# Hybrid transformer layer: dilated attention, gated linear attention, convolutional gated feed-forward

A Trainium2 kernel in Tile, and a series of changes to it. Each change is traced through the code, then its result is given.

The weights arrive as [128, 2048] slices of `wp`; `piece` loads each, save three left to `piece_in_blocks`, into a `raw` tile and forms an F32R high part `hi` and low part `lo`, either with ScalarE and VectorE in `split` or, for uncut pieces of even index, with an accumulating DMA on `nc.gpsimd`. TensorE multiplies these parts into the four `psm` banks, and the results are evacuated to `blk`, `tmp` and `gbufs` tiles. The stages of attention and of gated linear attention are closures in the list `side`, which `pump` places between the weight pieces and which use the four `psx` banks. Two layer norms and a gated feed-forward in three parts follow, with the output sums in eight `ACC` blocks. All tiles come from tags with fixed slot counts, and the framework's semaphores, derived from the reads and writes of each tile, order the engines and DMAs.

## The inputs

The reference program's inputs, by name, type and shape:

~~~text
x: float32 [1, 256, 2048]
w_in: float32 [1, 2048, 19472]
gla_gate_w: float32 [1, 16, 1024]
gla_gate_b: float32 [1, 1024]
gla_norm_g: float32 [1, 512]
w_proj_a: float32 [1, 1024, 2048]
w_proj_b: float32 [1, 2048, 2048]
w_out: float32 [1, 2048, 2048]
rel_bias: float32 [32, 24]
ln1_g: float32 [1, 2048]
ln1_b: float32 [1, 2048]
ffn_w_gate: float32 [1, 2048, 5632]
ffn_w_up: float32 [1, 2048, 5632]
ffn_conv_w: float32 [1, 3, 5632]
ffn_conv_b: float32 [1, 5632]
ffn_w_down: float32 [1, 5632, 2048]
ln2_g: float32 [1, 2048]
ln2_b: float32 [1, 2048]
~~~

## The kernel

This version passes the check below.

~~~python
import math
from contextlib import ExitStack
import numpy as np
import concourse.bass as bass
import concourse.tile as tile
from concourse import mybir
from concourse._compat import with_exitstack
from concourse.masks import make_identity
F32 = mybir.dt.float32
F32R = mybir.dt.float32r
AF = mybir.ActivationFunctionType
ALU = mybir.AluOpType
AX = mybir.AxisListType
P = 128
S = 256
D = 2048
NH = 8
HD = 128
GH = 4
DFF = 5632
NF = DFF // P
RANK = 16
CH = 64
DILS = (1, 4, 16)
SPAN = 128
NBUCKET = 32
MAXDIST = 2048
EPS = 1e-5
ALPHA = 2.0 ** 0.25
TAU = 16.0
NEG = -1e30
FSPLIT = (20, 20, 4)
C_GQ = 9216
C_GK = C_GQ + 1024
C_GV = C_GK + 1024
C_GR = C_GV + 2048
C_GL = C_GR + 2048
C_MA = C_GL + RANK
C_MB = C_MA + D
P_GB = 0
P_NG = 8
P_L1G = 12
P_L1B = 28
P_CW = 44
P_CB = P_CW + 3 * NF
NPAR = P_CB + NF
@with_exitstack
def hybrid_layer(ctx: ExitStack, tc: tile.TileContext, wp, xt, wgl, gw, par, relb, onehot, ln2, out):
    nc = tc.nc
    cpool = ctx.enter_context(tc.tile_pool(name="cpool", bufs=1))
    wpool = ctx.enter_context(tc.tile_pool(name="wpool", bufs=2))
    bpool = ctx.enter_context(tc.tile_pool(name="bpool", bufs=1))
    tpool = ctx.enter_context(tc.tile_pool(name="tpool", bufs=2))
    psm = ctx.enter_context(tc.tile_pool(name="psm", bufs=4, space=bass.MemoryType.PSUM))
    psx = ctx.enter_context(tc.tile_pool(name="psx", bufs=4, space=bass.MemoryType.PSUM))
    dpool = ctx.enter_context(tc.tile_pool(name="dpool", bufs=1, space=bass.MemoryType.DRAM))
    ACT_LN_EXP = "natural_log_exp_and_others"
    def act_set(name, after):
        with tc.issue_after(after.ins):
            nc.scalar.preload_act_table_set(name)
    loaded = nc.scalar.preload_act_table_set(ACT_LN_EXP)
    n_blk = [0]
    def blk(name, dt=F32):
        n_blk[0] += 1
        return bpool.tile([P, 512], dt, tag="blk", name=f"{name}_{n_blk[0]}", bufs=NBLK)
    def tmp(name, dt=F32):
        n_blk[0] += 1
        return tpool.tile([P, S], dt, tag="tmp", name=f"{name}_{n_blk[0]}", bufs=NTMP)
    def big(name, shape, dt=F32):
        n_blk[0] += 1
        return tpool.tile([P, *shape], dt, tag="big", name=f"{name}_{n_blk[0]}", bufs=4)
    def few(name, n, bufs=4):
        n_blk[0] += 1
        return tpool.tile([P, n], F32, tag=name, name=f"{name}_{n_blk[0]}", bufs=bufs)
    def bank(name):
        n_blk[0] += 1
        return psx.tile([P, 512], F32, tag="psx", name=f"{name}_{n_blk[0]}")
    def mbank(name):
        n_blk[0] += 1
        return psm.tile([P, 512], F32, tag="psm", name=f"{name}_{n_blk[0]}")
    one = cpool.tile([P, 1], F32, name="one")
    nc.vector.memset(one, 1.0)
    eps = cpool.tile([P, 1], F32, name="eps")
    nc.gpsimd.memset(eps, EPS)
    n_piece = [0]
    def split(hi, lo, src, engine=nc.vector):
        nc.scalar.activation(hi, src, AF.Copy)
        engine.tensor_tensor(lo, src, hi.bitcast(F32), op=ALU.subtract)
    def piece_in_blocks(i, on_pool=None):
        ws = []
        if on_pool is not None:
            raws = wpool.tile([P, 2048], F32, tag="raw", name=f"raw_{i}", bufs=3)
            nc.sync.dma_start(raws, wp[i])
        for c in range(4):
            cols = slice(c * 512, (c + 1) * 512)
            if on_pool is None:
                raw = blk("braw")
                nc.sync.dma_start(raw, wp[i, :, cols])
            else:
                raw = raws[:, cols]
            ws.append((blk("bhi", F32R), blk("blo", F32R)))
            split(*ws[-1], raw, nc.gpsimd if c in (on_pool or ()) else nc.vector)
        return ws
    def piece(before=(None,)):
        i = n_piece[0]
        n_piece[0] += 1
        raw = wpool.tile([P, 2048], F32, tag="raw", name=f"raw_{i}", bufs=3)
        hi = wpool.tile([P, 2048], F32R, tag="whi", name=f"whi_{i}", bufs=3)
        lo = wpool.tile([P, 2048], F32R, tag="wlo", name=f"wlo_{i}", bufs=3)
        if len(before) == 1 and i % 2 == 0:
            nc.sync.dma_start(raw, wp[i])
            nc.scalar.activation(hi, raw, AF.Copy)
            nc.scalar.activation(lo, hi.bitcast(F32), AF.Copy, scale=-1.0)
            nc.gpsimd.dma_start(lo, raw if i % 4 else wp[i], accum_op=ALU.add)
            return hi, lo
        n = 2048 // len(before)
        for k, f in enumerate(before):
            if f is not None:
                f()
            c = slice(k * n, (k + 1) * n)
            nc.sync.dma_start(raw[:, c], wp[i, :, c])
            split(hi[:, c], lo[:, c], raw[:, c])
        return hi, lo
    side = []
    def pump(n=1):
        for _ in range(n):
            if side:
                side.pop(0)()
    def drain():
        while side:
            side.pop(0)()
    def xtiles(name):
        return [bpool.tile([P, 4, 512], F32R, tag="xhl", name=f"{name}_{j}", bufs=4) for j in range(4)]
    X = xtiles("x")
    def load_x(j):
        def f():
            xr = blk("xraw")
            nc.sync.dma_start(xr, xt[:, j * 512 : (j + 1) * 512])
            k = slice(2 * (j % 2), 2 * (j % 2) + 2)
            xv = xr.rearrange("p (k t) -> p k t", k=2)
            split(X[j // 2][:, k, :S], X[j // 2][:, k, S:], xv)
        return f
    def xkc(xs, kc):
        return xs[kc // 4][:, kc % 4, :]
    def b_tile(name, parts, opnd, nk):
        ps = mbank(name)
        for kc in range(nk):
            hi, lo = parts(kc)
            xo = opnd(kc)
            nc.tensor.matmul(ps, hi, xo, start=(kc == 0), stop=False)
            nc.tensor.matmul(ps[:, S:], lo, xo[:, :S], start=False, stop=(kc == nk - 1))
        return ps
    def b16(name, opnd, cuts=1):
        hi, lo = piece((None,) * cuts)
        sl = lambda kc: (hi[:, kc * P : (kc + 1) * P], lo[:, kc * P : (kc + 1) * P])
        return b_tile(name, sl, opnd, 16)
    def b16_three(names, opnd, second):
        by_cols = lambda hi, lo: lambda kc: [a[:, kc * P : (kc + 1) * P] for a in (hi, lo)]
        ws = [by_cols(*piece((None,) * 4))]
        by_blk = lambda b: lambda kc: [a[:, (kc % 4) * P : (kc % 4 + 1) * P] for a in b[kc // 4]]
        ws.append(by_blk(second))
        ws.append(by_blk(piece_in_blocks(n_piece[0] + 1, (0, 1))))
        n_piece[0] += 2
        pss = [mbank(n) for n in names]
        for kc in range(16):
            xo = opnd(kc)
            for w, ps in zip(ws, pss):
                h, l = w(kc)
                nc.tensor.matmul(ps, h, xo, start=(kc == 0), stop=False)
                nc.tensor.matmul(ps[:, S:], l, xo[:, :S], start=False, stop=(kc == 15))
        return pss
    def evacuate(name, pss):
        out = []
        for ps in pss:
            out.append(blk(name))
            nc.scalar.activation(out[-1], ps, AF.Copy)
        return out
    def b_sum(ps, dst):
        a = tmp("pa")
        nc.scalar.activation(a, ps[:, :S], AF.Copy)
        nc.vector.tensor_tensor(dst, ps[:, S:], a, op=ALU.add)
    def a_part(ps, xo, hi, lo, t, first, last):
        xh = xo[:, t * P : (t + 1) * P]
        xl = xo[:, S + t * P : S + (t + 1) * P]
        nc.tensor.matmul(ps, xh, hi, start=first, stop=False)
        nc.tensor.matmul(ps, xh, lo, start=False, stop=False)
        nc.tensor.matmul(ps, xl, hi, start=False, stop=last)
    def a_chunk(name, opnd, nk, first=None, n_pump=1):
        pss = [mbank(f"{name}_t{t}") for t in range(2)]
        for k0 in range(0, nk, 4):
            hi, lo = piece(first(k0 // 4)) if first else piece()
            for k in range(4):
                kc = k0 + k
                w = slice(k * 512, (k + 1) * 512)
                for t in range(2):
                    a_part(pss[t], opnd(kc), hi[:, w], lo[:, w], t, kc == 0, kc == nk - 1)
            pump(n_pump)
        return pss
    def a_pair_by_half(name, opnd, second):
        hi, lo = piece()
        n_piece[0] += 1
        cols = [slice(k * 512, (k + 1) * 512) for k in range(4)]
        pcs = [[(hi[:, c], lo[:, c]) for c in cols], second]
        pss = [[mbank(f"{name}_t{t}") for t in range(2)] for _ in pcs]
        for t in range(2):
            for ws, ps in zip(pcs, pss):
                for k in range(4):
                    a_part(ps[t], opnd(k), *ws[k], t, k == 0, k == 3)
        return pss
    xop = lambda kc: xkc(X, kc)
    ident = cpool.tile([P, P], F32, name="ident")
    make_identity(nc, ident)
    prm = cpool.tile([P, NPAR], F32, name="prm")
    nc.gpsimd.dma_start(prm, par)
    pc = lambda c: prm[:, c : c + 1]
    ones = cpool.tile([P, P], F32, name="ones")
    nc.gpsimd.memset(ones, 1.0)
    rmask = cpool.tile([P, 512], F32, name="rmask")
    nc.gpsimd.memset(rmask, 1.0)
    nc.gpsimd.memset(rmask.rearrange("p (c t) -> p c t", t=CH)[:, :, 0:1], 0.0)
    gbufs = []
    for i in range(3):
        g = cpool.tile([P, S + 2], F32, name=f"gbuf{i}")
        nc.gpsimd.memset(g[:, 0:2], 0.0)
        gbufs.append(g)
    bvs = dpool.tile([NH, 3, 384], F32, name="bvs")
    bvd = dpool.tile([NH, 3, 32, 384], F32, name="bvd")
    rb = cpool.tile([NBUCKET + 1, 24], F32, name="rb")
    nc.sync.dma_start(rb, relb)
    def distances(g):
        o = blk("oh")[: NBUCKET + 1, :384]
        nc.sync.dma_start(o, onehot[:, g * 384 : (g + 1) * 384])
        def f():
            pb = bank("pbias")
            nc.tensor.matmul(pb[:NH, :384], rb[:, g * NH : (g + 1) * NH], o, start=True, stop=True)
            bv = blk("bv")
            nc.vector.tensor_copy(bv[:NH, :384], pb[:NH, :384])
            nc.sync.dma_start(bvs[:, g], bv[:NH, :384])
        return f
    def copies():
        nc.sync.dma_start(bvd, bvs[:, :, None, :].to_broadcast([NH, 3, 32, 384]))
    side.extend([lambda: None] * 4 + [distances(g) for g in range(3)] + [copies])
    scale = HD ** -0.5
    YA = [None] * NH
    def attend(h, qk, vs, hp, hv):
        st = {}
        def bias():
            T = big("bias", (3, S))
            r = bvd[h]
            for q in range(0, P, 32):
                src = bass.AP(r.tensor, r.offset + 127 - q, [[383, 32], [32 * 384, 3], [1, S]])
                nc.gpsimd.dma_start(T[q : q + 32], src)
            st["T"] = T
        def scores(g):
            def f():
                if not g:
                    st["s"] = blk("s0")[:, :384], big("s1", (768,))
                q, k = qk[g][hp][:, :S], qk[g][hp][:, S:]
                ps = bank("ps")
                for t in range(2):
                    n = (t + 1) * P
                    pt = ps[:, t * P : t * P + n]
                    nc.tensor.matmul(pt, q[:, t * P : (t + 1) * P], k[:, :n], start=True, stop=True)
                    s = st["s"][t][:, g * n : (g + 1) * n]
                    nc.vector.scalar_tensor_tensor(s, pt, scale, st["T"][:, g, S - n :], op0=ALU.mult, op1=ALU.add)
            return f
        def soft(t):
            def f():
                s = st["s"][t]
                nm = few("nm", 1)
                nc.vector.tensor_reduce(nm, s, axis=AX.X, op=ALU.max, negate=True)
                l = few("l", 1)
                nc.scalar.activation(s, s, AF.Exp, bias=nm, accum_out=l)
                rl = few("rl", 1)
                nc.vector.reciprocal(rl, l)
                nc.vector.tensor_scalar_mul(s, s, rl)
            return f
        def turn(g):
            def f():
                pt = bank("ppt")
                s0, s1 = st["s"]
                nc.tensor.transpose(pt[:, 0:P], s0[:, g * P : (g + 1) * P], ident)
                for kt in range(2):
                    c = g * S + kt * P
                    nc.tensor.transpose(pt[:, (kt + 1) * P : (kt + 2) * P], s1[:, c : c + P], ident)
                p = blk("pT")[:, :384]
                nc.scalar.activation(p, pt[:, :384], AF.Copy)
                st["p", g] = p
            return f
        def mix(g):
            def f():
                if not g:
                    st["po"] = bank("po")[:, :S]
                po, p = st["po"], st["p", g]
                v0, v1 = (vs[g][t][:, hv * P : (hv + 1) * P] for t in range(2))
                nc.tensor.matmul(po, v0, p[:, :S], start=(g == 0), stop=False)
                nc.tensor.matmul(po[:, P:], v1, p[:, S:], start=False, stop=(g == 2))
                if g == 2:
                    y = blk("ya", F32R)
                    split(y[:, :S], y[:, S:], po)
                    YA[h] = y
            return f
        return bias, [scores(g) for g in range(3)], [soft(0), soft(1), turn(0), turn(1), mix(0), turn(2), mix(1), mix(2)]
    def both(a, b):
        for x, y in zip(a, b):
            side.extend([x, y])
    for half in range(2):
        vs = []
        for g in range(3):
            starts = None
            if half == 0 and g == 0:
                starts = lambda j: [load_x(2 * j), None, load_x(2 * j + 1), None]
            with tc.issue_after(loaded.ins):
                pss = a_chunk("v", xop, 16, starts, n_pump=1 + half)
            vs.append(evacuate("v", pss))
        for pr in range(2):
            qk = []
            st = [attend(4 * half + 2 * pr + j, qk, vs, j, 2 * pr + j) for j in range(2)]
            for g in range(3):
                two = [blk("qk") for _ in range(2)]
                for which in range(2):
                    for j in range(2):
                        ps = b16("qk", xop)
                        b_sum(ps, two[j][:, which * S : (which + 1) * S])
                        pump()
                qk.append(two)
                if not g:
                    both(st[0][:1], st[1][:1])
                both(st[0][1][g : g + 1], st[1][1][g : g + 1])
            both(st[0][2], st[1][2])
    GK, GQ, GV = [], [], []
    for dst in (GK, GQ):
        for h in range(GH):
            b = blk("gqk")
            for j in range(2):
                ps = b16("gqk", xop)
                b_sum(ps, b[:, j * S : (j + 1) * S])
                pump(2)
            dst.append(b)
    drain()
    glr = tmp("glr")
    nc.gpsimd.dma_start(glr, wgl)
    glh = tmp("glh", F32R)
    gll = tmp("gll", F32R)
    split(glh, gll, glr)
    places = [slice(r, r + RANK) for r in (0, 32, 64)]
    stack = slice(0, 64 + RANK)
    gws = []
    for j in range(2):
        w = blk("gws")
        nc.gpsimd.memset(w[stack], 0.0)
        for r in places:
            nc.gpsimd.dma_start(w[r], gw[:, j * 512 : (j + 1) * 512])
        gws.append(blk("gwp", F32R))
        nc.scalar.activation(gws[j][stack], w[stack], AF.Copy)
        r = places[1]
        nc.vector.tensor_tensor(gws[j][r], w[r], gws[j][r].bitcast(F32), op=ALU.subtract)
    gl = tmp("gl")
    nc.gpsimd.memset(gl[stack], 0.0)
    pg = bank("pgl")
    for kc in range(16):
        w = slice(kc * RANK, (kc + 1) * RANK)
        xo = xop(kc)
        nc.tensor.matmul(pg[:RANK], glh[:, w], xo, start=(kc == 0), stop=False)
        nc.tensor.matmul(pg[:RANK, S:], gll[:, w], xo[:, :S], start=False, stop=(kc == 15))
    nc.scalar.activation(gl[:RANK], pg[:RANK, :S], AF.Copy)
    nc.vector.tensor_tensor(gl[:RANK], pg[:RANK, S:], gl[:RANK], op=ALU.add)
    for r in places[1:]:
        nc.sync.dma_start(gl[r], gl[:RANK])
    glp = tmp("glp", F32R)
    nc.scalar.activation(glp[stack], gl[stack], AF.Copy)
    r = places[2]
    nc.vector.tensor_tensor(glp[r], gl[r], glp[r].bitcast(F32), op=ALU.subtract)
    O = [None] * 8
    def gla(h):
        st = {}
        def gate():
            pz = bank("pz")
            z = blk("gz")
            for j in range(2):
                dt = 2 * h + j
                c = slice(j * S, (j + 1) * S)
                nc.tensor.matmul(pz[:, c], gws[h // 2][stack, (dt % 4) * P : (dt % 4 + 1) * P], glp[stack], start=True, stop=True)
                nc.scalar.activation(z[:, c], pz[:, c], AF.Identity, bias=pc(P_GB + dt))
            a = blk("ga")
            nc.scalar.activation(a, z, AF.Abs)
            nc.scalar.activation(a, a, AF.Exp, scale=-1.0)
            nc.scalar.activation(a, a, AF.Ln, bias=one)
            nc.vector.scalar_tensor_tensor(z, z, 0.0, a, op0=ALU.min, op1=ALU.subtract)
            c = blk("gc")
            nc.vector.tensor_tensor_scan(c, rmask, z, 0.0, op0=ALU.mult, op1=ALU.add)
            st["c"] = c
        def decay():
            c = st["c"]
            e1 = blk("ge1")
            nc.scalar.activation(e1, c, AF.Exp, scale=1.0 / TAU)
            e2 = blk("ga")
            nc.scalar.activation(e2, c, AF.Exp, scale=-1.0 / TAU)
            c4 = c.rearrange("p (n t) -> p n t", t=CH)
            d = blk("gz")
            d4 = d.rearrange("p (n t) -> p n t", t=CH)
            last = c4[:, :, CH - 1 : CH].to_broadcast([P, 8, CH])
            nc.vector.tensor_tensor(d4, last, c4, op=ALU.subtract)
            nc.scalar.activation(d, d, AF.Exp, scale=1.0 / TAU)
            st["e1"], st["e2"], st["e3"] = e1, e2, d
        def keys():
            q, k = GQ[h], GK[h]
            e1, e2, e3 = st["e1"], st["e2"], st["e3"]
            nc.vector.scalar_tensor_tensor(q, q, 256.0 ** -0.5, e1, op0=ALU.mult, op1=ALU.mult)
            xk = [big("xk", (2, 3, 2, CH)) for _ in range(2)]
            grp = lambda g: xk[g // 3][:, :, g % 3]
            v = lambda a: a.rearrange("p (j n t) -> p j n t", j=2, t=CH)
            k4, i4, n4, e14 = v(k), v(e2), v(e3), v(e1)
            tt = lambda o, a, b: nc.vector.tensor_tensor(o, a, b, op=ALU.mult)
            tt(grp(0), k4[:, :, 0:2], i4[:, :, 0:2])
            tt(grp(3), k4[:, :, 2:4], i4[:, :, 2:4])
            nc.scalar.activation(grp(1)[:, :, 1], grp(0)[:, :, 1], AF.Copy)
            nc.scalar.activation(grp(4)[:, :, 1], grp(3)[:, :, 1], AF.Copy)
            tt(grp(1)[:, :, 0], k4[:, :, 0], n4[:, :, 0])
            tt(grp(2)[:, :, 1], k4[:, :, 1], n4[:, :, 1])
            tt(grp(4)[:, :, 0], k4[:, :, 2], n4[:, :, 2])
            l1 = e14[:, :, 1, CH - 1 : CH].to_broadcast([P, 2, CH])
            l2 = e14[:, :, 2, CH - 1 : CH].to_broadcast([P, 2, CH])
            tt(grp(2)[:, :, 0], grp(1)[:, :, 0], l1)
            qx = tmp("qx")
            q4, qx4 = v(q), qx.rearrange("p (j n t) -> p j n t", j=2, t=CH)
            nc.scalar.activation(qx4[:, :, 0], q4[:, :, 2], AF.Copy)
            tt(qx4[:, :, 1], q4[:, :, 3], l2)
            st["qx"] = qx
            st["xk"] = xk
        def att():
            xk, q, qx = st["xk"], GQ[h], st["qx"]
            pa = bank("patt")
            for grp, c, n, col in ((0, 0, 1, 0), (1, 1, 1, 64), (2, 2, 2, 128), (3, 2, 1, 256), (4, 3, 1, 320)):
                for j in range(2):
                    x = qx[:, j * P : (j + 1) * P] if n == 2 else q[:, j * S + c * CH : j * S + (c + 1) * CH]
                    nc.tensor.matmul(
                        pa[:, col : col + n * CH],
                        xk[grp // 3][:, j, grp % 3].rearrange("p a t -> p (a t)"),
                        x, start=(j == 0), stop=(j == 1),
                    )
            a = blk("att")
            nc.scalar.activation(a[:, :384], pa[:, :384], AF.Copy)
            av = a.rearrange("p (b c) -> p b c", b=2)[:, :, :P]
            nc.gpsimd.affine_select(
                av, av, [[0, 2], [1, P]], ALU.is_ge, 0.0, base=0, channel_multiplier=-1
            )
            st["a"] = a
        def outs():
            a = st["a"]
            pos, sqs = [], []
            for pr in range(2):
                po = bank("pgo")
                for j in range(2):
                    e = slice((2 * pr + j) * P, (2 * pr + j + 1) * P)
                    nc.tensor.matmul(po[:, j * S : (j + 1) * S], GV[h][0][:, e], a[:, :S], start=True, stop=False)
                    nc.tensor.matmul(po[:, j * S + P : (j + 1) * S], GV[h][1][:, e], a[:, S:384], start=False, stop=True)
                sq = blk("sq")
                nc.scalar.activation(sq, po, AF.Square)
                pos.append(po)
                sqs.append(sq)
            nc.vector.tensor_tensor(sqs[0], sqs[0], sqs[1], op=ALU.add)
            ss = tmp("pa")
            nc.vector.tensor_tensor(ss, sqs[0][:, :S], sqs[0][:, S:], op=ALU.add)
            pn = bank("pn")
            nc.tensor.matmul(pn[:, :S], ones, ss, start=True, stop=True)
            rs = tmp("rs")
            nc.scalar.activation(rs, pn[:, :S], AF.Ln, scale=1.0 / 512, bias=eps)
            nc.scalar.activation(rs, rs, AF.Exp, scale=-0.5)
            rb2 = rs[:, None, :].to_broadcast([P, 2, S])
            for pr in range(2):
                o = blk("o")
                nc.vector.tensor_tensor(
                    o.rearrange("p (j t) -> p j t", j=2), pos[pr].rearrange("p (j t) -> p j t", j=2), rb2, op=ALU.mult
                )
                O[2 * h + pr] = o
        return [gate, decay, keys, att], outs
    for h in range(GH):
        stages, o = gla(h)
        side.extend(stages)
        GV.append(evacuate("gv", a_chunk("gv", xop, 16, n_pump=2)))
        side.append(o)
    drain()
    YP = []
    yop = lambda kc: YA[kc]
    for i in range(8):
        hi, lo = piece()
        b = blk("yp")
        for j in range(2):
            sl = lambda kc, j=j: (
                hi[:, kc * S + j * P : kc * S + (j + 1) * P],
                lo[:, kc * S + j * P : kc * S + (j + 1) * P],
            )
            ps = b_tile("yp", sl, yop, 8)
            b_sum(ps, b[:, j * S : (j + 1) * S])
        YP.append(b)
    OB = []
    for e in range(16):
        ps = b16("gr", xop)
        g = tmp("gr")
        b_sum(ps, g)
        sg = tmp("sg")
        nc.scalar.activation(sg, g, AF.Sigmoid)
        nc.vector.scalar_tensor_tensor(sg, sg, pc(P_NG + e % 4), g, op0=ALU.mult, op1=ALU.mult)
        j = slice((e % 2) * S, (e % 2 + 1) * S)
        nc.vector.tensor_tensor(sg, sg, O[e // 2][:, j], op=ALU.mult)
        o = blk("ob", F32R)
        split(o[:, :S], o[:, S:], sg)
        OB.append(o)
    YH = []
    oop = lambda kc: OB[kc]
    for d in range(16):
        j = slice((d % 2) * S, (d % 2 + 1) * S)
        y = tmp("y")
        for br in range(2):
            ps = b16("m", xop)
            m = tmp("gr")
            b_sum(ps, m)
            sg = tmp("sg")
            gated = nc.scalar.activation(sg, m, AF.Sigmoid)
            if br == 0:
                nc.vector.tensor_tensor(y, sg, YP[d // 2][:, j], op=ALU.mult)
            else:
                pb = b16("pb", oop)
                yb = tmp("yb")
                b_sum(pb, yb)
                nc.vector.tensor_tensor(yb, yb, sg, op=ALU.mult)
                nc.vector.tensor_tensor(y, y, yb, op=ALU.add)
        o = blk("yh", F32R)
        split(o[:, :S], o[:, S:], y)
        YH.append(o)
    act_set(ACT_LN_EXP, gated)
    R = []
    s1 = blk("s12")
    cen = tmp("cen")
    hop = lambda kc: YH[kc]
    r_of = lambda d: R[d // 2][:, (d % 2) * S : (d % 2 + 1) * S]
    def residual(d):
        if d % 2 == 0:
            R.append(blk("r"))
        xo = xop(d)
        r = r_of(d)
        nc.gpsimd.tensor_tensor(r, xo[:, :S].bitcast(F32), xo[:, S:].bitcast(F32), op=ALU.add)
        if d:
            nc.vector.scalar_tensor_tensor(r, r, ALPHA, cen, op0=ALU.mult, op1=ALU.subtract)
    for d in range(16):
        if d == 8:
            up0 = piece_in_blocks(n_piece[0] + 9)
        if d == 0:
            residual(0)
        r = r_of(d)
        ps = b16("wo", hop, 4 if d == 15 else 1)
        if d == 0:
            nc.vector.scalar_tensor_tensor(r, r, ALPHA, ps[:, :S], op0=ALU.mult, op1=ALU.add)
            nc.vector.tensor_tensor(r, r, ps[:, S:], op=ALU.add)
            pm = bank("pcen")
            nc.tensor.matmul(pm[:, :S], ones, r, start=True, stop=True)
            nc.scalar.activation(cen, pm[:, :S], AF.Copy, scale=1.0 / P)
            nc.vector.tensor_tensor(r, r, cen, op=ALU.subtract)
            nc.vector.tensor_copy(s1[:, :S], r)
            nc.scalar.activation(s1[:, S:], r, AF.Square)
            residual(1)
            residual(2)
            continue
        if d < 14:
            residual(d + 2)
        nc.vector.tensor_tensor(r, r, ps[:, :S], op=ALU.add)
        nc.vector.tensor_tensor(r, r, ps[:, S:], op=ALU.add)
        sq = tmp("sg")
        nc.scalar.activation(sq, r, AF.Square)
        if d < 15:
            nc.gpsimd.tensor_tensor(s1[:, :S], s1[:, :S], r, op=ALU.add)
            nc.gpsimd.tensor_tensor(s1[:, S:], s1[:, S:], sq, op=ALU.add)
    pn = [bank("pln") for _ in range(2)]
    for p, c in zip(pn, (0, S)):
        nc.tensor.matmul(p[:, :S], ones, s1[:, c : c + S], start=True, stop=False)
    nc.tensor.matmul(pn[0][:, :S], ones, r, start=False, stop=True)
    summed = nc.tensor.matmul(pn[1][:, :S], ones, sq, start=False, stop=True)
    m2 = tmp("m2")
    nc.scalar.activation(m2, pn[0][:, :S], AF.Square, scale=1.0 / D)
    mu = tmp("mu")
    nc.scalar.activation(mu, pn[0][:, :S], AF.Copy, scale=1.0 / D)
    nc.vector.scalar_tensor_tensor(m2, pn[1][:, :S], 1.0 / D, m2, op0=ALU.mult, op1=ALU.subtract)
    nc.scalar.activation(m2, m2, AF.Ln, bias=eps)
    nc.scalar.activation(m2, m2, AF.Exp, scale=-0.5)
    keep = bank("keep")
    with tc.issue_after(summed.ins):
        for _ in range(4):
            nc.tensor.matmul(keep, ones, s1, start=True, stop=True)
    X1 = xtiles("x1")
    for d in range(16):
        (nc.vector if d < 4 else nc.gpsimd).tensor_tensor(r_of(d), r_of(d), mu, op=ALU.subtract)
    for d in range(16):
        r, hi, lo = r_of(d), X1[d // 4][:, d % 4, :S], X1[d // 4][:, d % 4, S:]
        b = pc(P_L1B + d)
        nc.vector.scalar_tensor_tensor(r, r, pc(P_L1G + d), m2, op0=ALU.mult, op1=ALU.mult)
        main = nc.scalar.activation(hi, r, AF.Identity, bias=b)
        if d == 11:
            held = main
        nc.vector.scalar_tensor_tensor(lo, r, b, hi.bitcast(F32), op0=ALU.add, op1=ALU.subtract)
    for d in range(16):
        nc.scalar.activation(r_of(d), r_of(d), AF.Identity, bias=pc(P_L1B + d))
    ACC = [[blk("acc") for _ in range(4)] for _ in range(2)]
    def back(n, t):
        def f():
            pt = bank("pback")
            for j in range(4):
                d = 4 * n + j
                src = R[d // 2][:, (d % 2) * S + t * P : (d % 2) * S + (t + 1) * P]
                nc.tensor.transpose(pt[:, j * P : (j + 1) * P], src, ident)
            nc.scalar.activation(ACC[t][n], pt, AF.Copy, scale=ALPHA)
        return f
    side.extend(back(n, t) for n in range(4) for t in range(2))
    G2, B2 = [], []
    f0 = 0
    x1op = lambda kc: xkc(X1, kc)
    stats = [tpool.tile([P, 4, 6], F32, tag=f"st{t}", name=f"st{t}", bufs=1) for t in range(2)]
    for part, nf in enumerate(FSPLIT):
        last = part == len(FSPLIT) - 1
        H = []
        if last:
            for which, dst in ((0, G2), (1, B2)):
                for n in range(4):
                    b = blk("ln2")
                    src = ln2[which : which + 1, n * 512 : (n + 1) * 512].to_broadcast([P, 512])
                    nc.gpsimd.dma_start(b, src)
                    dst.append(b)
            last_piece = piece_in_blocks(n_piece[0] + 2 * nf + 3)
        for f in range(f0, f0 + nf):
            if f == 0:
                early = dict(zip("gun", b16_three(("fg", "fu", "fg"), x1op, up0)))
            ps = early["g"] if f == 0 else early["n"] if f == 1 else b16("fg", x1op)
            g = gbufs[f % 3]
            b_sum(ps, g[:, 2:])
            c = tmp("gr")
            w = lambda i: pc(P_CW + i * NF + f)
            nc.scalar.activation(c, g[:, 0:S], AF.Identity, scale=w(0), bias=pc(P_CB + f))
            nc.vector.scalar_tensor_tensor(c, g[:, 1 : S + 1], w(1), c, op0=ALU.mult, op1=ALU.add)
            nc.vector.scalar_tensor_tensor(c, g[:, 2 : S + 2], w(2), c, op0=ALU.mult, op1=ALU.add)
            sg = tmp("sg")
            gated = nc.scalar.activation(sg, c, AF.Silu)
            if f == 1:
                with tc.issue_after(held.ins):
                    ps = b16("fu", x1op, 1)
            else:
                ps = early["u"] if f == 0 else b16("fu", x1op)
            u = tmp("yb")
            b_sum(ps, u)
            nc.vector.tensor_tensor(u, u, sg, op=ALU.mult)
            hb = blk("h", F32R)
            split(hb[:, :S], hb[:, S:], u)
            H.append(hb)
            pump()
        drain()
        hk = lambda kc: H[kc]
        for n in range(0, 4, 2):
            if last and n == 2:
                two = a_pair_by_half("wd", hk, last_piece)
            else:
                two = [a_chunk("wd", hk, nf) for _ in range(2)]
            for t in range(2):
                for i in range(2):
                    a = ACC[t][n + i]
                    nc.vector.tensor_tensor(a, a, two[i][t], op=ALU.add)
                    if last:
                        nc.vector.bn_stats(stats[t][:, n + i, :], a)
        f0 += nf
    act_set(ACT_LN_EXP, gated)
    norm = []
    for t in range(2):
        mv = few("mv", 2, 2)
        nc.vector.bn_aggr(mv, stats[t].rearrange("p a b -> p (a b)"))
        rs = few("rs1", 1, 2)
        nc.scalar.activation(rs, mv[:, 1:2], AF.Ln, bias=eps)
        nc.scalar.activation(rs, rs, AF.Exp, scale=-0.5)
        ms = few("ms", 1, 2)
        nc.vector.scalar_tensor_tensor(ms, mv[:, 0:1], -1.0, rs, op0=ALU.mult, op1=ALU.mult)
        norm.append((mv[:, 0:1], rs, ms))
    for t in range(2):
        mean, rs, ms = norm[t]
        for n in range(4):
            a = ACC[t][n]
            o = out[t * P : (t + 1) * P, n * 512 : (n + 1) * 512]
            if n == 0:
                nc.scalar.activation(a, a, AF.Identity, scale=rs, bias=ms)
                nc.gpsimd.tensor_tensor(a, a, G2[n], op=ALU.mult)
                nc.gpsimd.tensor_tensor(a, a, B2[n], op=ALU.add)
            else:
                nc.vector.scalar_tensor_tensor(a, a, mean, G2[n], op0=ALU.subtract, op1=ALU.mult)
                nc.vector.scalar_tensor_tensor(a, a, rs, B2[n], op0=ALU.mult, op1=ALU.add)
            (nc.scalar if (t, n) == (1, 0) else nc.sync).dma_start(o, a)
NBLK = 35
NTMP = 12
def _by_rows(w, c, n):
    k = w.shape[0] // P
    return w[:, c : c + n].reshape(k, P, n).transpose(1, 0, 2).reshape(P, k * n)
def _pieces(w_in, w_proj_a, w_proj_b, w_out, gate, up, down):
    out = []
    b = lambda w, c: out.append(_by_rows(w, c, P))
    def a(w, c):
        for k in range(0, w.shape[0], 512):
            out.append(_by_rows(w[k : k + 512], c, 512))
    for half in range(2):
        for g in range(3):
            a(w_in, g * 3072 + 2048 + half * 512)
        for pr in range(2):
            for g in range(3):
                for which in range(2):
                    for j in range(2):
                        b(w_in, g * 3072 + which * 1024 + (4 * half + 2 * pr + j) * P)
    for c in (C_GK, C_GQ):
        for i in range(8):
            b(w_in, c + i * P)
    for h in range(GH):
        a(w_in, C_GV + h * 512)
    for i in range(8):
        out.append(_by_rows(w_proj_a, i * S, S))
    for i in range(16):
        b(w_in, C_GR + i * P)
    for d in range(16):
        b(w_in, C_MA + d * P)
        b(w_in, C_MB + d * P)
        b(w_proj_b, d * P)
    for d in range(16):
        b(w_out, d * P)
    f0 = 0
    for nf in FSPLIT:
        for f in range(f0, f0 + nf):
            b(gate, f * P)
            b(up, f * P)
        for n in range(4):
            a(down[f0 * P : (f0 + nf) * P], n * 512)
        f0 += nf
    return np.stack(out)
def _bucket_rows():
    out = np.zeros((NBUCKET + 1, 3, 384), np.float32)
    dist = np.arange(SPAN + 1, dtype=np.int64)
    half = NBUCKET // 2
    for g, dil in enumerate(DILS):
        d = dil * dist
        big = half + (
            np.log(np.maximum(d, 1).astype(np.float32) / np.float32(half))
            / np.float32(math.log(MAXDIST / half)) * np.float32(NBUCKET - half)
        ).astype(np.int32)
        bucket = np.where(d < half, d, np.minimum(big, NBUCKET - 1))
        out[NBUCKET, g] = NEG
        for off in range(SPAN + 1):
            j = 255 - dil * off
            if j >= 0:
                out[bucket[off], g, j] = 1.0
                out[NBUCKET, g, j] = 0.0
    return out.reshape(NBUCKET + 1, 3 * 384)
def _columns(v):
    return v.reshape(-1, P).T
def _layout(i):
    f = lambda k: np.asarray(i[k])
    w_in = f("w_in")[0]
    cw = f("ffn_conv_w")[0]
    par = np.concatenate(
        [_columns(f("gla_gate_b")[0]), _columns(f("gla_norm_g")[0]), _columns(f("ln1_g")[0]), _columns(f("ln1_b")[0])]
        + [_columns(cw[k]) for k in range(3)] + [_columns(f("ffn_conv_b")[0])],
        axis=1,
    )
    return {
        "wp": _pieces(
            w_in, f("w_proj_a")[0], f("w_proj_b")[0], f("w_out")[0],
            f("ffn_w_gate")[0], f("ffn_w_up")[0], f("ffn_w_down")[0],
        ),
        "xt": f("x")[0].T.reshape(16, P, S).transpose(1, 0, 2).reshape(P, 16 * S),
        "wgl": _by_rows(w_in, C_GL, RANK),
        "gw": f("gla_gate_w")[0],
        "par": par,
        "relb": np.concatenate([f("rel_bias"), np.ones((1, 24), np.float32)]),
        "onehot": _bucket_rows(),
        "ln2": np.stack([f("ln2_g")[0], f("ln2_b")[0]]),
    }
def kernel(**inputs):
    import concourse.bacc as bacc
    from concourse.bass_utils import run_bass_kernel_spmd
    nc = bacc.Bacc("TRN2", target_bir_lowering=False, num_devices=1)
    arrays, args = {}, []
    for name, a in _layout(inputs).items():
        a = np.ascontiguousarray(a)
        arrays[f"in_{name}"] = a
        args.append(nc.dram_tensor(f"in_{name}", a.shape, mybir.dt.from_np(a.dtype), kind="ExternalInput").ap())
    out = nc.dram_tensor("out_0", (S, D), F32, kind="ExternalOutput").ap()
    with tile.TileContext(nc) as tc:
        hybrid_layer(tc, *args, out)
    r = run_bass_kernel_spmd(nc, [arrays], core_ids=[0])
    return np.asarray(r.results[0]["out_0"]).reshape(1, S, D)
~~~

## The check

Each version is built for the chip and then run in the instruction-level simulator with its race detector on. The run must end, and the outputs must be finite and agree with the reference within bounds. A version can fail by a data race (a PSUM bank conflict among them), a semaphore race, a deadlock, NaN or inf, wrong values, a read of memory that it has not written, or a refusal by the build. The simulator fills memory that was never written with NaN and refuses most reads of bytes that still belong to an earlier tile. Tile gives a tile its slot at its first write; tiles of one tag take their slots in the order in which the code first writes them, while other ready work may be reordered; a deadlock over slots is found when the kernel is built.

## Change 1, to the kernel above

~~~diff
--- before.py
+++ after.py
@@ -104,10 +104,10 @@
     def piece(before=(None,)):
         i = n_piece[0]
         n_piece[0] += 1
-        raw = wpool.tile([P, 2048], F32, tag="raw", name=f"raw_{i}", bufs=3)
+        raw = wpool.tile([P, 2048], F32, tag="raw", name=f"raw_{i}", bufs=4)
         hi = wpool.tile([P, 2048], F32R, tag="whi", name=f"whi_{i}", bufs=3)
         lo = wpool.tile([P, 2048], F32R, tag="wlo", name=f"wlo_{i}", bufs=3)
-        if len(before) == 1 and i % 2 == 0:
+        if len(before) == 1 and i % 3 == 0:
             nc.sync.dma_start(raw, wp[i])
             nc.scalar.activation(hi, raw, AF.Copy)
             nc.scalar.activation(lo, hi.bitcast(F32), AF.Copy, scale=-1.0)
~~~

The change declares `raw` in `piece` with four buffers in place of three and sends every third uncut piece, in place of every second, down the accumulating-DMA path. Two things are to be checked: whether the pools together fit in an SBUF partition at the slot count that tag `raw` takes, and whether `piece` and `piece_in_blocks` may declare that tag with `bufs=4` and `bufs=3`.

A `[P, 2048]` F32 tile takes 8 KiB of a partition. With four `raw` slots `wpool` holds 32 + 24 + 24 = 80 KiB. `bpool` holds 35 × 2 KiB of `blk` and 4 × 8 KiB of `xhl`, 102 KiB; `tpool` holds 24.75 KiB and `cpool` about 7.1 KiB. That is about 213.9 KiB, above the roughly 208 KiB usable by the page "SBUF — State Buffer" of the Trainium skill. With three slots it is about 205.9 KiB.

Every call of `piece` declares tag `raw` with `bufs=4`. `piece_in_blocks` declares it with `bufs=3`, only under `if on_pool is not None`. The call for `up0` passes no `on_pool`. At `f == 0`, `b16_three` passes `(0, 1)` and so reaches `raws = wpool.tile(...)`.

Tiles of one tag share one set of slots, which has one count, and here three is asked of a set of four. The build refuses that declaration. The size fault is met later, because a pool's size is settled only after its tiles are declared.

Verdict: the build refuses it.

Result: the version was refused by the build.

~~~text
AssertionError: In a pool, same tags must have the same bufs, align_bytes and offset, but bufs 3 != 4 or align_bytes 32 != 32 or offset None != None for raw
  line 788, in kernel: hybrid_layer(tc, *args, out)
  line 631, in hybrid_layer: early = dict(zip("gun", b16_three(("fg", "fu", "fg"), x1op, up0)))
  line 162, in b16_three: ws.append(by_blk(piece_in_blocks(n_piece[0] + 1, (0, 1))))
  line 92, in piece_in_blocks: raws = wpool.tile([P, 2048], F32, tag="raw", name=f"raw_{i}", bufs=3)
~~~

## Change 2, to the kernel above

~~~diff
--- before.py
+++ after.py
@@ -105,7 +105,7 @@
         i = n_piece[0]
         n_piece[0] += 1
         raw = wpool.tile([P, 2048], F32, tag="raw", name=f"raw_{i}", bufs=3)
-        hi = wpool.tile([P, 2048], F32R, tag="whi", name=f"whi_{i}", bufs=3)
+        hi = wpool.tile([P, 2048], F32R, tag="whi", name=f"whi_{i}", bufs=2)
         lo = wpool.tile([P, 2048], F32R, tag="wlo", name=f"wlo_{i}", bufs=3)
         if len(before) == 1 and i % 2 == 0:
             nc.sync.dma_start(raw, wp[i])
@@ -689,8 +689,8 @@
                 nc.vector.scalar_tensor_tensor(a, a, mean, G2[n], op0=ALU.subtract, op1=ALU.mult)
                 nc.vector.scalar_tensor_tensor(a, a, rs, B2[n], op0=ALU.mult, op1=ALU.add)
             (nc.scalar if (t, n) == (1, 0) else nc.sync).dma_start(o, a)
-NBLK = 35
-NTMP = 12
+NBLK = 29
+NTMP = 14
 def _by_rows(w, c, n):
     k = w.shape[0] // P
     return w[:, c : c + n].reshape(k, P, n).transpose(1, 0, 2).reshape(P, k * n)
~~~

The change gives `whi` two buffers in place of three, lowers `NBLK` from 35 to 29 and raises `NTMP` from 12 to 14. Two things are to be checked: whether every first write of a `blk` tile finds one of 29 slots free or freed by work that does not depend on it, and whether two `whi` slots cover every `hi` tile held at once.

When the `wo` loop reaches `d == 8`, the live `blk` tiles are 16 of `YH`, `s1`, and five of `R`, since `residual(d + 2)` has reached row 9: 22. For `up0`, `piece_in_blocks` takes `braw`, `bhi` and `blo` per column block. Three blocks leave six parts; the fourth `braw` makes 29. The fourth `bhi` finds no slot.

That `braw` is released only by the waiting split. The six parts are read by `b16_three`, and `s1` and `R` by the norm, all after the loop. Every `wo` product reads all of `YH`, which is freed only in the matmuls of `d = 15`. `R[5]` follows the fourth `bhi` and `blo` in tag order, so `residual(10)` waits. The products of `d = 10` to 13 lack their rows and keep all four `psm` banks; `d = 14` gets none, and `d = 15` never runs. The circle is closed.

The two `whi` slots hold the pieces of `d = 14` and 15, which wait on those banks; no matmul group needs a third.

Verdict: it deadlocks.

Result: the version deadlocked.

~~~text
DeadlockException: Deadlock detected!
Tile bhi_833_8963 (needed by I-8965, InstActivation from kernel.py::87) is waiting for a slot of tag 'blk' of pool 'bpool' (bufs=29); all of that tag's slots are held by bhi_824_8945, bhi_827_8951, bhi_830_8957, blo_825_8946, blo_828_8952, blo_831_8958, braw_832_8961, r_802_8553, r_805_8605, r_809_8695, r_814_8791, r_819_8887, s12_800_8551, yh_604_6425, yh_617_6566, yh_630_6708, yh_643_6849, yh_656_6991, yh_669_7132, yh_682_7274, yh_695_7415, yh_708_7557, yh_721_7698, yh_734_7840, yh_747_7981, yh_760_8123, yh_773_8264, yh_786_8406, yh_799_8547.
Tile wo_850_9262 (needed by I-9263, InstMatmult from kernel.py::150) is waiting for a slot of tag 'psm' of pool 'psm' (bufs=4); all of that tag's slots are held by wo_840_9070, wo_843_9118, wo_845_9166, wo_848_9214.
[cut]
~~~

## Change 3, to the kernel above

~~~diff
--- before.py
+++ after.py
@@ -105,14 +105,8 @@
         i = n_piece[0]
         n_piece[0] += 1
         raw = wpool.tile([P, 2048], F32, tag="raw", name=f"raw_{i}", bufs=3)
-        hi = wpool.tile([P, 2048], F32R, tag="whi", name=f"whi_{i}", bufs=3)
-        lo = wpool.tile([P, 2048], F32R, tag="wlo", name=f"wlo_{i}", bufs=3)
-        if len(before) == 1 and i % 2 == 0:
-            nc.sync.dma_start(raw, wp[i])
-            nc.scalar.activation(hi, raw, AF.Copy)
-            nc.scalar.activation(lo, hi.bitcast(F32), AF.Copy, scale=-1.0)
-            nc.gpsimd.dma_start(lo, raw if i % 4 else wp[i], accum_op=ALU.add)
-            return hi, lo
+        hi = wpool.tile([P, 2048], F32R, tag="whi", name=f"whi_{i}")
+        lo = wpool.tile([P, 2048], F32R, tag="wlo", name=f"wlo_{i}")
         n = 2048 // len(before)
         for k, f in enumerate(before):
             if f is not None:
@@ -689,8 +683,8 @@
                 nc.vector.scalar_tensor_tensor(a, a, mean, G2[n], op0=ALU.subtract, op1=ALU.mult)
                 nc.vector.scalar_tensor_tensor(a, a, rs, B2[n], op0=ALU.mult, op1=ALU.add)
             (nc.scalar if (t, n) == (1, 0) else nc.sync).dma_start(o, a)
-NBLK = 35
-NTMP = 12
+NBLK = 38
+NTMP = 14
 def _by_rows(w, c, n):
     k = w.shape[0] // P
     return w[:, c : c + n].reshape(k, P, n).transpose(1, 0, 2).reshape(P, k * n)
~~~

The change removes the accumulating-DMA path from `piece`, so that every piece goes through `split`, leaves `whi` and `wlo` at the pool's two buffers, and raises `NBLK` to 38 and `NTMP` to 14. Two things are to be checked: whether the resized pools fit in an SBUF partition, and whether two slots each of `whi` and `wlo` cover every piece whose matmuls are still outstanding.

Per partition, `wpool` now holds 3 × 8 KiB of `raw` and 2 × 8 KiB each of `whi` and `wlo`, 56 KiB. `bpool` holds 38 × 2 + 32 = 108 KiB, `tpool` 14 + 12 + 0.75 = 26.75 KiB, and `cpool` about 7.1 KiB. The sum, about 197.9 KiB, is under the roughly 208 KiB usable.

`a_chunk` multiplies one piece before it takes the next. `b16` and the `yp` loop use one piece each. `b16_three` and `a_pair_by_half` call `piece` once and keep their other weights in `blk` tiles. So no matmul needs two `whi` tiles, and a third piece waits only for the matmuls of the oldest.

Those matmuls need `hi` and `lo`, which take slots in the same order, and a `psm` bank. The largest groups, the `wd` pairs, take four banks of four, and each bank is emptied by copies or adds that read no later piece. `split` writes all 2048 columns, `lo` being `raw` minus `hi`, and `blk` and `tmp` only gain slots.

Verdict: it passes the check.

Result: the version passed the check.

## Change 4, on top of change 3

~~~diff
--- before.py
+++ after.py
@@ -68,7 +68,7 @@
         return tpool.tile([P, S], dt, tag="tmp", name=f"{name}_{n_blk[0]}", bufs=NTMP)
     def big(name, shape, dt=F32):
         n_blk[0] += 1
-        return tpool.tile([P, *shape], dt, tag="big", name=f"{name}_{n_blk[0]}", bufs=4)
+        return tpool.tile([P, *shape], dt, tag="big", name=f"{name}_{n_blk[0]}", bufs=7)
     def few(name, n, bufs=4):
         n_blk[0] += 1
         return tpool.tile([P, n], F32, tag=name, name=f"{name}_{n_blk[0]}", bufs=bufs)
@@ -163,11 +163,18 @@
                 nc.tensor.matmul(ps, h, xo, start=(kc == 0), stop=False)
                 nc.tensor.matmul(ps[:, S:], l, xo[:, :S], start=False, stop=(kc == 15))
         return pss
-    def evacuate(name, pss):
+    def halves(a):
+        return a.rearrange("p (a c) -> p a c", a=2)
+    def evacuate(name, pss, parts=False):
         out = []
         for ps in pss:
-            out.append(blk(name))
-            nc.scalar.activation(out[-1], ps, AF.Copy)
+            if parts:
+                two = blk(name, F32R), blk(name, F32R)
+                split(*two, ps)
+                out.append(two)
+            else:
+                out.append(blk(name))
+                nc.scalar.activation(out[-1], ps, AF.Copy)
         return out
     def b_sum(ps, dst):
         a = tmp("pa")
@@ -249,14 +256,15 @@
             def f():
                 if not g:
                     st["s"] = blk("s0")[:, :384], big("s1", (768,))
-                q, k = qk[g][hp][:, :S], qk[g][hp][:, S:]
-                ps = bank("ps")
+                q, k = (x[hp] for x in qk[g])
                 for t in range(2):
                     n = (t + 1) * P
-                    pt = ps[:, t * P : t * P + n]
-                    nc.tensor.matmul(pt, q[:, t * P : (t + 1) * P], k[:, :n], start=True, stop=True)
+                    ps = bank("ps")
+                    nc.tensor.matmul(ps[:, : 2 * n], q[:, t * P : (t + 1) * P], halves(k)[:, :, :n], start=True, stop=False)
+                    nc.tensor.matmul(ps[:, n : 2 * n], q[:, S + t * P : S + (t + 1) * P], k[:, :n], start=False, stop=True)
                     s = st["s"][t][:, g * n : (g + 1) * n]
-                    nc.vector.scalar_tensor_tensor(s, pt, scale, st["T"][:, g, S - n :], op0=ALU.mult, op1=ALU.add)
+                    for part, rest in ((ps[:, n : 2 * n], st["T"][:, g, S - n :]), (ps[:, :n], s)):
+                        nc.vector.scalar_tensor_tensor(s, part, scale, rest, op0=ALU.mult, op1=ALU.add)
             return f
         def soft(t):
             def f():
@@ -277,21 +285,25 @@
                 for kt in range(2):
                     c = g * S + kt * P
                     nc.tensor.transpose(pt[:, (kt + 1) * P : (kt + 2) * P], s1[:, c : c + P], ident)
-                p = blk("pT")[:, :384]
-                nc.scalar.activation(p, pt[:, :384], AF.Copy)
+                p = big("pT", (2, 384), F32R)
+                split(p[:, 0], p[:, 1], pt[:, :384])
                 st["p", g] = p
             return f
         def mix(g):
             def f():
                 if not g:
-                    st["po"] = bank("po")[:, :S]
+                    st["po"] = bank("po")
                 po, p = st["po"], st["p", g]
-                v0, v1 = (vs[g][t][:, hv * P : (hv + 1) * P] for t in range(2))
-                nc.tensor.matmul(po, v0, p[:, :S], start=(g == 0), stop=False)
-                nc.tensor.matmul(po[:, P:], v1, p[:, S:], start=False, stop=(g == 2))
+                v0, v1 = ([a[:, hv * P : (hv + 1) * P] for a in vs[g][t]] for t in range(2))
+                nc.tensor.matmul(po, v0[0], p[:, :, :S], start=(g == 0), stop=False)
+                nc.tensor.matmul(po[:, S:], v0[1], p[:, 0, :S], start=False, stop=False)
+                nc.tensor.matmul(halves(po)[:, :, P:], v1[0], p[:, :, S:], start=False, stop=False)
+                nc.tensor.matmul(po[:, S + P :], v1[1], p[:, 0, S:], start=False, stop=(g == 2))
                 if g == 2:
+                    f32 = tmp("yaf")
+                    b_sum(po, f32)
                     y = blk("ya", F32R)
-                    split(y[:, :S], y[:, S:], po)
+                    split(y[:, :S], y[:, S:], f32)
                     YA[h] = y
             return f
         return bias, [scores(g) for g in range(3)], [soft(0), soft(1), turn(0), turn(1), mix(0), turn(2), mix(1), mix(2)]
@@ -306,17 +318,22 @@
                 starts = lambda j: [load_x(2 * j), None, load_x(2 * j + 1), None]
             with tc.issue_after(loaded.ins):
                 pss = a_chunk("v", xop, 16, starts, n_pump=1 + half)
-            vs.append(evacuate("v", pss))
+            vs.append(evacuate("v", pss, parts=True))
         for pr in range(2):
             qk = []
             st = [attend(4 * half + 2 * pr + j, qk, vs, j, 2 * pr + j) for j in range(2)]
             for g in range(3):
-                two = [blk("qk") for _ in range(2)]
+                two = []
                 for which in range(2):
+                    hl = []
                     for j in range(2):
                         ps = b16("qk", xop)
-                        b_sum(ps, two[j][:, which * S : (which + 1) * S])
+                        f = tmp("qkf")
+                        b_sum(ps, f)
+                        hl.append(blk("qk", F32R))
+                        split(hl[j][:, :S], hl[j][:, S:], f)
                         pump()
+                    two.append(hl)
                 qk.append(two)
                 if not g:
                     both(st[0][:1], st[1][:1])
~~~

The change carries the attention's queries, keys, probabilities and values as `F32R` high and low parts, with `big` at seven buffers. Two things are to be checked: whether the matmuls in `scores` and `mix` put each partial product in the columns and accumulation group that are later summed, and whether the `blk` and `big` tiles live at once fit their slots and SBUF.

Each `qk` block holds the high part in columns 0–255 and the low part in 256–511. In `scores`, one bank per `t` takes `q` high times `halves(k)[:, :, :n]` in 2n columns, at most 512; `q` low times `k` high adds to columns n to 2n. Two vector operations add both ranges, scaled, to the bias. In `mix`, the first matmul at `g == 0` starts all 512 columns of `po`. `v0[1]` adds to 256–511, `v1[0]` to 128–255 and 384–511, `v1[1]` to 384–511, and `b_sum` adds the halves. Only the first matmul in each bank starts; by the page "PSUM — Partial Sum Buffer" of the Trainium skill the later ones add, as every column they address is set.

In code order `blk` peaks in the `GK` loop: 12 `v` parts, 12 `qk`, six `YA`, three `gqk`, one `s0`, 34 of 38. `big` peaks at two `s1` and four `pT`, six of seven. The pools take 7.1 + 56 + 108 + 35.75, about 206.9 KiB of roughly 208. Each first write finds a slot that earlier work has freed.

Verdict: it passes the check.

Result: the version passed the check.

## Change 5, to the kernel above

This one passes the check and is taken as given; later changes start from it.

~~~diff
--- before.py
+++ after.py
@@ -105,13 +105,13 @@
         i = n_piece[0]
         n_piece[0] += 1
         raw = wpool.tile([P, 2048], F32, tag="raw", name=f"raw_{i}", bufs=3)
-        hi = wpool.tile([P, 2048], F32R, tag="whi", name=f"whi_{i}", bufs=3)
+        hi = wpool.tile([P, 2048], F32R, tag="whi", name=f"whi_{i}", bufs=2)
         lo = wpool.tile([P, 2048], F32R, tag="wlo", name=f"wlo_{i}", bufs=3)
         if len(before) == 1 and i % 2 == 0:
             nc.sync.dma_start(raw, wp[i])
             nc.scalar.activation(hi, raw, AF.Copy)
             nc.scalar.activation(lo, hi.bitcast(F32), AF.Copy, scale=-1.0)
-            nc.gpsimd.dma_start(lo, raw if i % 4 else wp[i], accum_op=ALU.add)
+            nc.gpsimd.dma_start(lo.bitcast(F32), raw, accum_op=ALU.add)
             return hi, lo
         n = 2048 // len(before)
         for k, f in enumerate(before):
@@ -689,8 +689,8 @@
                 nc.vector.scalar_tensor_tensor(a, a, mean, G2[n], op0=ALU.subtract, op1=ALU.mult)
                 nc.vector.scalar_tensor_tensor(a, a, rs, B2[n], op0=ALU.mult, op1=ALU.add)
             (nc.scalar if (t, n) == (1, 0) else nc.sync).dma_start(o, a)
-NBLK = 35
-NTMP = 12
+NBLK = 38
+NTMP = 14
 def _by_rows(w, c, n):
     k = w.shape[0] // P
     return w[:, c : c + n].reshape(k, P, n).transpose(1, 0, 2).reshape(P, k * n)
~~~

## Change 6, on top of change 5

~~~diff
--- before.py
+++ after.py
@@ -89,7 +89,7 @@
     def piece_in_blocks(i, on_pool=None):
         ws = []
         if on_pool is not None:
-            raws = wpool.tile([P, 2048], F32, tag="raw", name=f"raw_{i}", bufs=3)
+            raws = wpool.tile([P, 2048], F32, tag="raw", name=f"raw_{i}", bufs=4)
             nc.sync.dma_start(raws, wp[i])
         for c in range(4):
             cols = slice(c * 512, (c + 1) * 512)
@@ -111,7 +111,7 @@
             nc.sync.dma_start(raw, wp[i])
             nc.scalar.activation(hi, raw, AF.Copy)
             nc.scalar.activation(lo, hi.bitcast(F32), AF.Copy, scale=-1.0)
-            nc.gpsimd.dma_start(lo.bitcast(F32), raw, accum_op=ALU.add)
+            nc.gpsimd.dma_start(lo, raw if i % 4 else wp[i], accum_op=ALU.add)
             return hi, lo
         n = 2048 // len(before)
         for k, f in enumerate(before):
~~~

The change declares the `raw` tile of `piece_in_blocks` with four buffers and makes the accumulating DMA write `lo` as `F32R`, from `raw` or `wp[i]`. Two things are to be checked: whether the accumulating DMA may write an `F32R` destination from either `F32` source, and whether tag `raw`, declared with `bufs=3` in `piece` and `bufs=4` here, gets slots that fit in SBUF.

`lo` is F32R, and both sources, `raw` and `wp[i]`, are F32. Accumulating and casting in flight are available to a DMA whose descriptors GpSimd writes, and `nc.gpsimd` issues this one. `raw` is an unmodified copy of `wp[i]`, so either source leaves the weight minus `hi`. This place holds.

Every call of `piece` declares tag `raw` with `bufs=3`, beginning with the first `v` chunk. `piece_in_blocks` declares it with `bufs=4`, under `if on_pool is not None`. The call for `up0` leaves `on_pool` at None and takes `blk` tiles instead. At `f == 0`, `b16_three` calls `piece_in_blocks(n_piece[0] + 1, (0, 1))`, and `raws = wpool.tile(...)` asks for four slots under a tag that already has three. One tag is one set of slots with one count, so the build refuses the declaration.

Four `raw` slots would also make `wpool` 32 + 16 + 24 = 72 KiB, and with 108, 26.75 and about 7.1 KiB the pools would need about 213.9 KiB of roughly 208. That second fault is met later, since a pool's size is settled after its tiles are declared.

Verdict: the build refuses it.

Result: the version was refused by the build.

~~~text
AssertionError: In a pool, same tags must have the same bufs, align_bytes and offset, but bufs 4 != 3 or align_bytes 32 != 32 or offset None != None for raw
  line 788, in kernel: hybrid_layer(tc, *args, out)
  line 631, in hybrid_layer: early = dict(zip("gun", b16_three(("fg", "fu", "fg"), x1op, up0)))
  line 162, in b16_three: ws.append(by_blk(piece_in_blocks(n_piece[0] + 1, (0, 1))))
  line 92, in piece_in_blocks: raws = wpool.tile([P, 2048], F32, tag="raw", name=f"raw_{i}", bufs=4)
~~~

## Change 7, on top of change 5

~~~diff
--- before.py
+++ after.py
@@ -111,7 +111,7 @@
             nc.sync.dma_start(raw, wp[i])
             nc.scalar.activation(hi, raw, AF.Copy)
             nc.scalar.activation(lo, hi.bitcast(F32), AF.Copy, scale=-1.0)
-            nc.gpsimd.dma_start(lo.bitcast(F32), raw, accum_op=ALU.add)
+            nc.gpsimd.dma_start(lo, raw if i % 4 else wp[i], accum_op=ALU.add)
             return hi, lo
         n = 2048 // len(before)
         for k, f in enumerate(before):
~~~

The change makes the accumulating DMA write `lo` as `F32R` without the bitcast and take its source from `wp[i]` when `i % 4` is zero and from `raw` otherwise. Two things are to be checked: whether a DMA issued on `nc.gpsimd` may accumulate an `F32` source into an `F32R` destination, and whether `wp[i]` holds the same values, element for element, as `raw`.

The DMA is `nc.gpsimd.dma_start(lo, raw if i % 4 else wp[i], accum_op=ALU.add)`, with an F32 source and an F32R destination. The page "DMA: Bandwidth & Descriptors" of the Trainium skill gives per-element accumulation and casting to DMAs issued from GpSimd, and says that a float32r destination always casts. The issuing engine is the one that both features need. ScalarE writes `lo` as minus `hi` first, the DMA reads and rewrites it, and the matmuls read it after that. These accesses to one tile are ordered by semaphores, so nothing else touches `lo` while the sum is in flight, and each element is named once.

`nc.sync.dma_start(raw, wp[i])` copies the whole [128, 2048] slice, and no other line writes that tile; `wp` is an input that the kernel never writes. Row and column therefore match in both sources. The path takes even `i`: `i % 4 == 2` adds `raw`, and `i % 4 == 0` adds `wp[i]`. Each leaves the same weight minus `hi`, rounded to F32R by the DMA that writes it.

Verdict: it passes the check.

Result: the version passed the check.
